# A change to a kernel

A Trainium2 kernel in Tile. Each change is traced through the code before it is run; then its result is given, and at the end why.

## The inputs

From the reference program:

~~~python
D_MODEL = 1024
BATCH = 1
SEQ = 512
DEPTH = 1
D_MIX = D_MODEL
HEAD_DIM = 64
ATTN_HEADS = (D_MIX // 2) // HEAD_DIM
ATTN_DIM = ATTN_HEADS * HEAD_DIM
CONV_DIM = D_MIX - ATTN_DIM
CONV_K = 3
IDX_HEADS = 8
IDX_DIM = 64
IDX_SCALE = (IDX_DIM ** -0.5) * (IDX_HEADS ** -0.5)
TOPK_KEYS_MAX = 256
QUERY_BLOCK = 128
ROPE_THETA = 500000.0
ROPE_DIM = HEAD_DIM // 4
N_EXPERTS = 64
TOP_K_EXPERTS = 8
EXPERT_DIM = 256
SHARED_DIM = 256
ROUTED_SCALE = 2.5
DISPATCH_BLOCK = 128
EPS = 1e-6
IN_SPLITS = (CONV_DIM, CONV_DIM, CONV_DIM, ATTN_DIM, ATTN_DIM, ATTN_DIM,
             IDX_HEADS * IDX_DIM, IDX_DIM, IDX_HEADS)
IN_COLS = sum(IN_SPLITS)
DEPTH_2 = 2
CHUNK = 64
Q_BLOCK = 128
N_MIXERS = 2
N_A = (DEPTH_2 + 1) // 2
N_B = DEPTH_2 // 2
MLA_HEADS = 8
MLA_NOPE = 128
MLA_ROPE = 64
MLA_V = 128
MLA_Q_RANK = 384
MLA_KV_RANK = 256
MLA_IN = MLA_Q_RANK + MLA_KV_RANK + MLA_ROPE
ROPE_THETA_2 = 10000.0
DIFF_HEADS = 8
DIFF_HEAD_DIM = 64
DIFF_V = 2 * DIFF_HEAD_DIM
def setup_inputs(seed=0):
    out = dict(first_inputs(seed))
    for name, value in second_inputs(seed + 1).items():
        if name != "x":
            out[name + "_2"] = value
    return out
def setup_inputs(seed=0):
    import zlib
    import numpy as np
    out = dict(_drawn_inputs(seed))
    spreads = {}
    factors = {'q_norm_g': 8.0,
     'k_norm_g': 8.0,
     'kidx_norm_g': 5.12,
     'mla_g_q_2': 8.0,
     'mla_g_kv_2': 8.0,
     'diff_lam_k1_2': 2.908,
     'diff_lam_q2_2': 56.472,
     'diff_lam_k2_2': 200.0,
     'diff_g_sub_2': 70.75}
    for name, (base, spread) in spreads.items():
        noise = np.random.default_rng([zlib.crc32(name.encode()), seed]).standard_normal(out[name].shape)
        drawn = base * np.exp(spread * noise) if base else spread * noise
        out[name] = __import__('jax').numpy.asarray(drawn.astype(out[name].dtype))
    for name, factor in factors.items():
        out[name] = (out[name] * factor).astype(out[name].dtype)
    return out
~~~

## The kernel

This version passes the check below. Parts that the changes do not touch are left out, as marked.

~~~python
import math
from contextlib import ExitStack, contextmanager
import numpy as np
import concourse.bass as bass
import concourse.tile as tile
from concourse import mybir
from concourse.bass import IndirectOffsetOnAxis
from concourse._compat import with_exitstack
F32 = mybir.dt.float32
F32R = mybir.dt.float32r
BF16 = mybir.dt.bfloat16
I32 = mybir.dt.int32
# ... lines 13 to 19 left out
NT = 4
# ... lines 21 to 60 left out
class _Stream:
    def __init__(self, k, jobs, raw=4, ahead=1):
        self.k, self.jobs = k, jobs
        self.raw, self.ahead = raw, ahead
        self.nd = self.ns = self.ng = 0
# ... lines 66 to 118 left out
    def get(self, joint=False):
        i = self.ng
        self.ng += 1
# ... lines 122 to 156 left out
class _K:
# ... lines 158 to 170 left out
    def slot(self, dt=F32, name="s", shape=None):
        t = self.heap.tile([128, 2048], dt, name=name, tag="h")
        return t
    def ps(self):
        return self.psum.tile([128, 512], F32, name="b", tag="b")
    def sm(self, shape, name, dt=F32, bufs=None):
        return self.small.tile(shape, dt, name=name, bufs=bufs)
# ... lines 178 to 180 left out
    def phase(self):
        with self.tc.tile_pool(name="const", bufs=1) as self.const, self.tc.tile_pool(name="small", bufs=2) as self.small:
# ... lines 183 to 193 left out
        mm(ps, s[0], m[1], start=start, stop=False)
        mm(ps, s[1], m[0], start=False, stop=False)
        mm(ps, s[0], m[0], start=False, stop=stop)
# ... lines 197 to 229 left out
        ps = self.ps()
# ... lines 231 to 242 left out
    def proj(self, hT, nk, tiles, n=512, hook=None, w=None):
        ps = [self.ps() for _ in range(NT)]
# ... lines 245 to 294 left out
        w, ps = self.head.pop(0)
# ... lines 296 to 396 left out
    def heads_T(self, dst, ps, g=None, scale=None):
# ... lines 398 to 675 left out
        ps = self.proj(hT, 8, (0, 4), hook=ada_feed)
# ... lines 677 to 904 left out
    def moe_consts(self):
        nc, V, a, P = self.nc, self.nc.vector, self.a, self.outer
# ... lines 907 to 909 left out
        self.iota_b = P.tile([128, 256], BF16, name="iota_b")
        V.tensor_copy(self.iota_b, io)
        pi = P.tile([128, 1], I32, name="pidi")
        nc.gpsimd.iota(pi, pattern=[[0, 1]], base=0, channel_multiplier=1)
        self.pid = P.tile([128, 1], F32, name="pid")
        V.tensor_copy(self.pid, pi)
        self.before = P.tile([128, 128], BF16, name="before")
        V.tensor_scalar(self.before, self.iota_b[:, :128], self.pid, None, OP.is_gt)
        self.ident_b = P.tile([128, 128], BF16, name="ident_b")
        V.tensor_copy(self.ident_b, self.ident)
        self.ones = P.tile([128, 128], BF16, name="ones")
        V.memset(self.ones, 1.0)
        self.rb = P.tile([128, NE], F32, name="rb")
        self.row(self.rb, a["router_bias"], 0, NE)
        self.tie = P.tile([NE, NE + 1], F32, name="tie")
        tf = tmp[:NE, 384:384 + NE + 1]
        V.tensor_copy(tf[:, :NE], self.iota_b[:NE, :NE])
        V.tensor_copy(tf[:, NE:], self.pid[:NE])
        V.tensor_scalar(self.tie, tf, -1.0, float(FIX), OP.mult, OP.add)
        V.tensor_scalar(self.tie, self.tie, 0.0, float(1 << 17), OP.max, OP.mult)
        V.scalar_tensor_tensor(self.tie, tf, -1.0, self.tie, op0=OP.mult, op1=OP.add)
        V.tensor_scalar(self.tie, self.tie, float(NE - 1), None, OP.add)
        self.evb = P.tile([NE, 2], BF16, name="evb")
        V.tensor_copy(self.evb, self.pid[:NE].to_broadcast([NE, 2]))
        self.slot_row = P.tile([128, 1], F32, name="slot_row")
        V.tensor_scalar(self.slot_row, self.pid, float(S), None, OP.add)
        self.idc = P.tile([128, NT, 3], BF16, name="idc")
        V.tensor_copy(self.idc[:, :, 0], self.pid.to_broadcast([128, NT]))
        for tt in range(NT):
            V.memset(self.idc[:, tt, 1:2], float(tt * 128))
        V.memset(self.idc[:, :, 2:3], 1.0)
        self.acc = self.dram.tile([S + CAP, D], F32, name="acc")
    def moe_pads(self):
        nc, V = self.nc, self.nc.vector
        z = self.t2k()
        V.memset(z, 0.0)
        for i in range(2):
            nc.sync.dma_start(out=self.acc[S:, i * 512:i * 512 + 512], in_=z)
    def moe_cols(self, hT, i, q, ks=range(8)):
        w, n, ps = self.head[i]
        for kc in ks:
            xH, xL = hT(kc)
            self.mm3(ps[:n, q], (w[0][:, kc], w[1][:, kc]), (xH[:, q], xL[:, q]), kc == 0, kc == 7)
    def moe_block(self, hT, h2d, x1d):
        nc, V, a, st = self.nc, self.nc.vector, self.a, self.st
        st.raw, st.ahead = MOE_RAW, 0
        late = slice(256, 512)
        self.moe_cols(hT, 0, late)
        units = self.moe_units()
        blocks = [(ranks, b, rows) for ranks, nb in units for b, rows in enumerate(nb)]
        NB = len(blocks)
        iota_b, pid, before, ident_b, ones = self.iota_b, self.pid, self.before, self.ident_b, self.ones
        rb, tie, evb, slot_row, idc = self.rb, self.tie, self.evb, self.slot_row, self.idc
        ms = self.slot(F32, "ms")
        dummy = self.sm([128, 1], "dummy", bufs=1)
        nc.scalar.activation(dummy, pid, AF.Sigmoid)
        rt = self.t2k()[:NE]
        nc.scalar.activation(rt, self.head[0][2][:NE], AF.Copy)
        st.pump(st.ns)
        st.more()
        acc = self.acc
        Mb = self.const.tile([128, NT, NE], BF16, name="Mb")
        Mp = self.const.tile([128, NT, NE], BF16, name="Mp")
        pos = self.const.tile([128, NT, NE], F32, name="pos")
        pos_b = self.const.tile([128, NT, NE], BF16, name="pos_b")
        g = self.const.tile([128, NT, NE], F32, name="g")
        vals = self.const.tile([128, NT, NE, 3], BF16, name="vals")
        perm_b = self.const.tile([NE, NE], BF16, name="perm_b")
        perm_r = self.const.tile([NE, NE], F32R, name="perm_r")
        self.perm = self.const.tile([1, NE], I32, name="perm")
        ig = self.const.tile([128, NB], I32, name="ig")
        isc = self.const.tile([128, NB], I32, name="isc")
        isc2 = self.const.tile([64, NB], I32, name="isc2")
        gt = self.const.tile([128, NB], F32, name="gt")
        def pack(v, g, tmp):
            rest = g
            for i in range(3):
                V.tensor_copy(v[:, :, :, i], rest)
                if i < 2:
                    r2 = tmp[i]
                    V.tensor_tensor(out=r2, in0=rest, in1=v[:, :, :, i], op=OP.subtract)
                    rest = r2
        def tables(c, ig, is_):
            n = c.shape[1]
            tk = self.sm([128, 8], "tk")[:, :n]
            nv = self.sm([128, 8], "nv")[:, :n]
            V.tensor_tensor(out=tk, in0=c[:, :, 0], in1=c[:, :, 1], op=OP.add)
            V.tensor_scalar(nv, c[:, :, 2], -1.0, 1.0, OP.mult, OP.add)
            V.scalar_tensor_tensor(ig, nv, 4096.0, tk, op0=OP.mult, op1=OP.add)
            V.scalar_tensor_tensor(is_, nv, slot_row, tk, op0=OP.mult, op1=OP.add)
        def gates(c, gt):
            V.tensor_tensor(out=gt, in0=c[:, :, 2], in1=c[:, :, 1], op=OP.add)
            V.tensor_tensor(out=gt, in0=gt, in1=c[:, :, 0], op=OP.add)
        cuts = [0, 2, 4] + list(range(8, NB, 8)) + [NB]
        pend = {}
        masks = {}
# ... lines 1006 to 1012 stand in the diff
                                in0=iota_b[:, None, b * 128:b * 128 + w].to_broadcast([128, NT, w]),
                                in1=pos_b[:, :, r + m:r + m + 1].to_broadcast([128, NT, w]), op=OP.is_equal)
        def cut(i):
            return max(c for c in cuts if c <= i), min(c for c in cuts if c > i)
        def table_step(i):
            lo, hi = cut(i)
            if i == lo:
                pend[0] = self.ps()
            if i not in masks:
                table_mask(i)
# ... lines 1023 to 1029 stand in the diff
                c = self.sm([128, 8, 3], "tc")
# ... lines 1031 to 1037 stand in the diff
            P = masks.pop(i)
            ranks = blocks[i][0]
            r, n = ranks[0], len(ranks)
            o = 32 + (i - lo) * 6
            for tt in range(NT):
                nc.tensor.matmul(ps[:, o:o + 3 * n], P[:, tt], vals[:, tt, r:r + n].rearrange("p n c -> p (n c)"),
                                 start=tt == 0, stop=tt == NT - 1)
        def gate_end(i, ps):
            lo, hi = cut(i)
            n = hi - lo
            c = self.sm([128, 8, 3], "tg")
            src = ps[:, 32:80].rearrange("p (n c) -> p n c", c=6)
            V.tensor_copy(c[:64, :n], src[:64, :n, 0:3])
            x = lo
            while x < hi:
                y = x
                while y < hi and len(blocks[y][0]) == len(blocks[x][0]):
                    y += 1
                s = 3 * (len(blocks[x][0]) - 1)
                V.tensor_copy(c[64:, x - lo:y - lo], src[64:, x - lo:y - lo, s:s + 3])
                x = y
            gates(c[:, :n], gt[:, lo:hi])
        nt = [0]
        def table_upto(n):
            while nt[0] < min(n, NB):
                table_step(nt[0])
                nt[0] += 1
        def gather(x, idx):
            nc.gpsimd.indirect_dma_start(out=x, out_offset=None, in_=h2d,
                                         in_offset=IndirectOffsetOnAxis(ap=idx, axis=0),
                                         bounds_check=S - 1, oob_is_err=False)
        def scatter(o, idx):
            nc.gpsimd.indirect_dma_start(out=acc, out_offset=IndirectOffsetOnAxis(ap=idx, axis=0),
                                         in_=o, in_offset=None, compute_op=OP.add)
        xg = self.tok_tiles("xg")
        ng = [0]
        def gather_upto(n):
            while ng[0] < min(n, NB):
                i = ng[0]
                table_upto(min(c for c in cuts if c > i))
                ranks, _, rows = blocks[i]
                rows += 64 * (len(ranks) - 1)
                gather(xg(i % 4)[:rows], ig[:rows, i:i + 1])
                ng[0] += 1
        te = lambda x: x.rearrange("p (t e) -> p t e", e=NE)
        def route():
            yield 1
            pst = self.ps()
            for tt in range(NT):
                self.tr(pst[:, tt * NE:tt * NE + NE], rt[:, tt * 128:tt * 128 + 128])
            sc, bz, wk, _ = [te(ms[:, i * 256:i * 256 + 256]) for i in range(4)]
            nc.scalar.activation(sc, te(pst[:, :NT * NE]), AF.Sigmoid)
            V.tensor_tensor(out=bz, in0=sc, in1=rb[:, None, :].to_broadcast([128, NT, NE]), op=OP.add)
            m8 = [self.sm([128, 8], "m8", bufs=4) for _ in range(NT)]
            for tt in range(NT):
                V.max(m8[tt], bz[:, tt])
            for tt in range(NT):
                V.match_replace(wk[:, tt], m8[tt], bz[:, tt], -3e38)
            V.tensor_tensor(out=Mb, in0=wk, in1=bz, op=OP.not_equal)
            yield 2
            psc, psm = self.ps(), self.ps()
            for tt in range(NT):
                nc.tensor.matmul(psc[:NE, 0:NE], ones[:, :NE], Mb[:, tt], start=tt == 0, stop=tt == NT - 1)
            for tt in range(NT):
                nc.tensor.matmul(psc[:NE, NE:NE + 2], Mb[:, tt], ones[:, 0:2], start=tt == 0, stop=tt == NT - 1)
            for tt in range(NT):
                nc.tensor.matmul(psm[:NE, tt * 128:tt * 128 + 128], Mb[:, tt], ident_b, start=True, stop=True)
            key = ms[:NE, 1536:1536 + NE + 1]
            V.scalar_tensor_tensor(key, psc[:NE, 0:NE + 1], float(NE), tie, op0=OP.mult, op1=OP.add)
            cm = ms[:NE, 1664:1664 + NE]
            V.tensor_scalar(cm, key[:, :NE], key[:, NE:], None, OP.is_gt)
            rank = self.sm([NE, 1], "rank", bufs=1)
            V.tensor_reduce(rank, cm, AX.X, OP.add)
            V.tensor_scalar(perm_b, iota_b[:NE, :NE], rank, None, OP.is_equal)
            MT = ms[:NE, 1280:1536].bitcast(BF16)
            nc.scalar.activation(MT, psm[:NE], AF.Copy)
            yield 1
            psp = self.ps()
            for tt in range(NT):
                nc.tensor.matmul(psp[:, tt * NE:tt * NE + NE], MT[:, tt * 128:tt * 128 + 128], perm_b,
                                 start=True, stop=True)
            V.tensor_copy(Mp, te(psp[:, :256]))
            psn = self.ps()
            nc.tensor.matmul(psn[:2, 0:NE], evb, perm_b, start=True, stop=True)
            V.tensor_copy(self.perm, psn[0:1, 0:NE])
            st.order = True
            yield 1
            psp = self.ps()
            for tt in range(NT):
                o = psp[:, tt * NE:tt * NE + NE]
                for t2 in range(tt + 1):
                    nc.tensor.matmul(o, before if t2 == tt else ones, Mp[:, t2], start=t2 == 0, stop=t2 == tt)
# ... lines 1130 to 1140 stand in the diff
            s4 = self.sm([128, NT], "gs", bufs=1)
            V.tensor_reduce(s4, gu, AX.X, OP.add)
            r4 = self.sm([128, NT], "gr", bufs=1)
            V.reciprocal(r4, s4)
            for tt in range(NT):
                V.tensor_scalar(gu[:, tt], gu[:, tt], r4[:, tt:tt + 1], 2.5, OP.mult, OP.mult)
            yield 2
            psg = self.ps()
            for tt in range(NT):
                self.tr(psg[:NE, tt * 128:tt * 128 + 128], gu[:, tt])
            gT = self.slot(F32R, "gt")[:NE]
            self.split(gT[:, 0:512], gT[:, 512:1024], psg[:NE])
            yield 1
            psg = self.ps()
            for tt in range(NT):
                for i in range(2):
                    nc.tensor.matmul(psg[:, tt * NE:tt * NE + NE], gT[:, i * 512 + tt * 128:i * 512 + tt * 128 + 128],
# ... lines 1158 to 1170 stand in the diff
                    self.moe_cols(hT, i, late, ks)
                    yield
            _, (_, _, g0), (_, _, g1), (_, _, u0) = self.head
            t = self.slot(F32R, "sht")
            sT = lambda f: (t[:, f * 512:f * 512 + 512], t[:, 1024 + f * 512:1536 + f * 512])
            def act(f, pg, pu):
                sg = self.t2k()
                nc.scalar.activation(sg, pg, AF.Silu)
                V.tensor_tensor(out=sg, in0=sg, in1=pu, op=OP.mult)
                self.split(*sT(f), sg)
            act(0, g0, u0)
            wH, wL = st.get()
            u1 = self.ps()
            for kc in range(8):
                self.mm3(u1, (wH[:, kc], wL[:, kc]), hT(kc), kc == 0, kc == 7)
                if kc % 2:
                    yield
            act(1, g1, u1)
            self.shT = sT
        def shared_down():
            wH, wL = st.get()
            sT = self.shT
            sh = self.slot(F32, "sh")
            for tt in range(NT):
                q = slice(tt * 128, tt * 128 + 128)
                o = sh[:, (tt % 2) * 1024:(tt % 2) * 1024 + 1024]
                for n in range(2):
                    ps = self.ps()
                    c = slice(n * 512, n * 512 + 512)
                    for f in range(2):
                        H, L = sT(f)
                        self.mm3(ps, (H[:, q], L[:, q]), (wH[:, f, c], wL[:, f, c]), f == 0, f == 1)
                    (nc.scalar.copy if n else V.tensor_copy)(o[:, c], ps)
                    if n:
                        nc.scalar.dma_start(out=acc[tt * 128:tt * 128 + 128], in_=o)
                    yield
        for i in range(NT):
            nc.gpsimd.memset(xg(i), 0.0)
        work = shared()
        for j, n in enumerate(route()):
            st.pump(st.ns)
            if j in MORE:
                st.more()
            for _ in range(n):
                next(work, None)
        for _ in work:
            pass
        def xpose(x):
            t = self.slot(F32R, "xet")
            xv = x.rearrange("p (d k) -> p k d", k=8)
            for j in range(2):
                self.trs(t[:, j * 512:j * 512 + 512].rearrange("p (a b) -> p a b", b=128),
                         t[:, 1024 + j * 512:1536 + j * 512].rearrange("p (a b) -> p a b", b=128),
                         [xv[:, 4 * j + i] for i in range(4)])
            r = lambda t: t.rearrange("p (a b) -> p a b", b=128)
            return r(t[:, :1024]), r(t[:, 1024:])
        def up(ps, xT, w, half):
            o = ps.rearrange("p (m n) -> p m n", m=2)
            for kk in range(4):
                kc = 4 * half + kk
                self.mm3(o, (xT[0][:, kc], xT[1][:, kc]), (w[0][:, :, kk], w[1][:, :, kk]), kc == 0, kc == 7)
        def act(sg, ps, rows):
            nc.scalar.activation(sg[rows, :256], ps[rows, :256], AF.Silu)
            V.tensor_tensor(out=sg[rows, 256:], in0=sg[rows, :256], in1=ps[rows, 256:], op=OP.mult)
        def act_t(sg):
            av = sg[:, 256:].rearrange("p (f k) -> p k f", k=2)
            t = self.small.tile([128, 256], F32, name="aet", bufs=4)
            ps = self.ps()
            for f in range(2):
                self.tr(ps[:, f * 128:f * 128 + 128], av[:, f])
            nc.scalar.activation(t, ps[:, :256], AF.Copy)
            return t
        def down(aT, w, gate, o, rows):
            for n in range(2):
                ps = self.ps()
                c = slice(n * 512, n * 512 + 512)
                for f in range(2):
                    nc.tensor.matmul(ps, aT[:, f * 128:f * 128 + 128], w[:, f, c], start=f == 0, stop=f == 1)
                if n:
                    nc.scalar.activation(o[rows, c], ps[rows], AF.Copy, scale=gate[rows])
# ... lines 1251 to 1262 left out
                    xT[b] = xpose(xg(b % 4))
        def acts(u, m, pss):
            ranks, nb = units[u]
            rows = slice(64 * m, 64 * m + 64) if len(ranks) > 1 else slice(0, 128)
            if m == 0:
                sgs[u] = [self.t2k("sg") for _ in nb]
            for sg, ps in zip(sgs[u], pss):
                act(sg, ps, rows)
            if m + 1 == len(ranks):
                ready.append(u)
        def acts_t():
            for u in ready:
                aTs[u] = [act_t(sg) for sg in sgs.pop(u)]
            ready.clear()
        def overflow():
            W = 96
            NB4 = 4
            psq = self.ps()
            for tt in range(NT):
                nc.tensor.matmul(psq[:NE, 0:2], Mp[:, tt], ones[:, 0:2], start=tt == 0, stop=tt == NT - 1)
            nc.tensor.matmul(psq[:NE, 2:4], perm_b, evb, start=True, stop=True)
            cap = self.sm([NE, 1], "cap", bufs=1)
            f2 = self.sm([NE, 1], "cap2", bufs=1)
            V.memset(cap, float(CAPS[0][1]))
            for (e, c0), (_, c1) in zip(CAPS, CAPS[1:]):
                V.tensor_scalar(f2, pid[:NE], float(e), float(c1 - c0), OP.is_ge, OP.mult)
                V.tensor_tensor(out=cap, in0=cap, in1=f2, op=OP.add)
            base = self.sm([NE, NB4], "base", bufs=1)
            for b in range(NB4):
                V.tensor_scalar(base[:, b:b + 1], cap, 128.0 * b, None, OP.add)
            cn = self.sm([NE, 4], "cn", bufs=1)
            V.tensor_copy(cn, psq[:NE, 0:4])
            fl = self.sm([NE, NB4], "fl", bufs=1)
            flb = self.sm([NE, NB4], "flb", BF16, bufs=1)
            V.tensor_tensor(out=fl, in0=cn[:, 0:1].to_broadcast([NE, NB4]), in1=base, op=OP.is_gt)
            V.tensor_copy(flb, fl)
            psf = self.ps()
            nc.tensor.matmul(psf[:NE, 0:NB4], before[:NE, :NE], flb, start=True, stop=True)
            nc.tensor.matmul(psf[:, NB4:2 * NB4], ones[:NE, :], flb, start=True, stop=True)
            tot = self.sm([128, NB4 + 1], "tot", bufs=1)
            V.memset(tot, 0.0)
            for b in range(NB4):
                V.tensor_tensor(out=tot[:, b + 1:b + 2], in0=tot[:, b:b + 1], in1=psf[:, NB4 + b:NB4 + b + 1], op=OP.add)
            pl = self.sm([NE, NB4], "pl", bufs=1)
            V.tensor_tensor(out=pl, in0=tot[:NE, 0:NB4], in1=psf[:NE, 0:NB4], op=OP.add)
            V.scalar_tensor_tensor(pl, fl, -4096.0, pl, op0=OP.mult, op1=OP.add)
            V.tensor_scalar(pl, pl, 4096.0, None, OP.add)
            lst = self.ps()
            tmp = self.slot(F32, "ms")[:NE].bitcast(BF16)
            oh = tmp[:, 0:NB4 * W].rearrange("p (a b) -> p a b", b=W)
            col = tmp[:, 1024:1024 + (NB4 + 2) * 128].rearrange("p (a b) -> p a b", b=128)
            V.tensor_copy(col[:, 0], cn[:, 2:3].to_broadcast([NE, 128]))
            V.tensor_copy(col[:, 1], pid[:NE].to_broadcast([NE, 128]))
            for b in range(NB4):
                V.tensor_scalar(oh[:, b], iota_b[:NE, :W], pl[:, b:b + 1], None, OP.is_equal)
                V.tensor_copy(col[:, 2 + b], base[:, b:b + 1].to_broadcast([NE, 128]))
            for i in range(3):
                for b in range(NB4):
                    nc.tensor.matmul(lst[:, i * W:i * W + W], col[:, i if i < 2 else 2 + b], oh[:, b],
                                     start=b == 0, stop=b == NB4 - 1)
            ll = self.const.tile([128, 3, W + 1], F32, name="ll")
            V.memset(ll, 0.0)
            V.tensor_copy(ll[:, :, 0:W], lst[:, 0:3 * W].rearrange("p (a b) -> p a b", b=W))
            li = self.const.tile([128, 1], I32, name="li")
            nov = self.const.tile([128, 1], I32, name="nov")
            V.tensor_copy(li, ll[:, 0, 0:1])
            V.tensor_copy(nov, tot[:, NB4:])
            self.over = (ll, W), li, nov
        transpose_in(0)
        for i, (op, u, m) in enumerate(ops):
            ranks, nb = units[u]
            if i == 2:
                for _ in shared_down():
                    table_upto(min(nt[0] + 1, 9))
            if i == 40:
                overflow()
            if i > len(ops) - 4:
                st.raw = 3
            if i == len(ops) - 8:
                X = self.tok_tiles("x1")
# ... lines 1343 to 1354 stand in the diff
                    up(ps, xT[b], w, 0)
                acts_t()
                w = st.get(True)
                for b, ps in zip(bs, pss):
                    up(ps, xT[b], w, 1)
                if m + 1 == len(ranks):
                    transpose_in(u + 1)
                    gather_upto(first[min(u + 2, len(units))] + 3)
                acts(u, m, pss)
            else:
                if u in ready:
                    acts_t()
                w = st.get()
                rows = slice(64 * m, 64 * m + 64) if len(ranks) > 1 else slice(0, 128)
                if m == 0:
                    outs[u] = []
                    for _ in nb:
                        if not half:
                            t = self.slot(F32, "eo")
                            half.extend([t[:, 1024:], t[:, :1024]])
                        outs[u].append(half.pop())
                for b, n in enumerate(nb):
                    i = first[u] + b
                    down(aTs[u][b], w, gt[:, i:i + 1], outs[u][b], rows)
                    scatter(outs[u][b][rows][:n], (isc2 if m else isc)[:n, i:i + 1])
        over, li, nov = self.over
        ll, W = over
        nreg = nc.values_load(nov[0:1, 0:1], min_val=0, max_val=W)
        with self.tc.For_i(0, nreg) as _:
            ereg = nc.sync.value_load(li[0:1, 0:1], min_val=0, max_val=NE - 1)
            wt = []
            src = {nm: a[nm][0, bass.ds(ereg, 1)].rearrange("e (p k) n -> p (e k) n", k=k)
                   for nm, k in (("w1", 8), ("w3", 8), ("w2", 2))}
            for i in range(2):
                wv = self.slot(F32, f"ov_{i}")
                v = wv.rearrange("p (m k n) -> p m k n", m=2, n=256)
                for m, nm in enumerate(("w1", "w3")):
                    nc.sync.dma_start(out=v[:, m], in_=src[nm][:, 4 * i:4 * i + 4])
                wt.append(wv)
            wv = self.slot(F32, "ov_w2")
            nc.sync.dma_start(out=wv.rearrange("p (k n) -> p k n", k=2), in_=src["w2"])
            wt.append(wv)
            oe = self.sm([128, NE], "ov_oe", bufs=1)
            V.tensor_scalar(oe, iota_b[:, :NE], ll[:, 1, 0:1], None, OP.is_equal)
            oeb = oe[:, None, :].to_broadcast([128, NT, NE])
            px = self.sm([128, NT], "ov_px", bufs=1)
            gx = self.sm([128, NT, 1], "ov_gx", bufs=1)
            tmp = te(self.t2k()[:, :256])
            V.tensor_tensor(out=tmp, in0=pos, in1=oeb, op=OP.mult)
            V.tensor_reduce(px, tmp, AX.X, OP.add)
            V.tensor_scalar(px, px, ll[:, 2, 0:1], None, OP.subtract)
            tmp = te(self.t2k()[:, :256])
            V.tensor_tensor(out=tmp, in0=g, in1=oeb, op=OP.mult)
            V.tensor_reduce(gx[:, :, 0], tmp, AX.X, OP.add)
# ... lines 1409 to 1415 stand in the diff
                for tt in range(NT):
                    nc.tensor.matmul(ps[:, o:o + 3], P[:, tt], v[:, tt], start=tt == 0, stop=tt == NT - 1)
            ig1 = self.sm([128, 1], "ov_ig", I32, bufs=1)
            is1 = self.sm([128, 1], "ov_is", I32, bufs=1)
            gt1 = self.sm([128, 1], "ov_gt", bufs=1)
            c, cg = self.sm([128, 8, 3], "tc")[:, :1], self.sm([128, 8, 3], "tg")[:, :1]
            V.tensor_copy(c[:, 0], ps[:, 0:3])
            V.tensor_copy(cg[:, 0], ps[:, 3:6])
            tables(c, ig1, is1)
            gates(cg, gt1)
            gather(xg(0), ig1)
            xTe = xpose(xg(0))
            H, L = self.slot(F32R, "wh"), self.slot(F32R, "wl")
            four = lambda t: t.rearrange("p (m k n) -> p m k n", m=2, n=256)
            ps = self.ps()
            for i in range(2):
                self.split(H, L, wt[i])
                up(ps, xTe, (four(H), four(L)), i)
            sg = self.t2k("sg")
            act(sg, ps, slice(0, 128))
            aT = act_t(sg)
            o = wt[0][:, :1024]
            down(aT, wt[2].rearrange("p (k n) -> p k n", k=2), gt1, o, slice(0, 128))
            scatter(o, is1)
            l2 = self.t2k()[:, 0:3 * W + 3].rearrange("p (a b) -> p a b", b=W + 1)
            V.tensor_copy(l2, ll)
            V.tensor_copy(ll[:, :, 0:W], l2[:, :, 1:W + 1])
            V.tensor_copy(li, ll[:, 0, 0:1])
        return X, acc
    def moe_sum(self, X, acc, xT, xd):
        E = self.tok_tiles("ar")
        for tt in range(NT):
            self.nc.sync.dma_start(out=E(tt), in_=acc[tt * 128:tt * 128 + 128])
        def prep(tt):
            V = self.nc.vector
            V.tensor_tensor(out=E(tt), in0=E(tt), in1=self.gate2, op=OP.mult)
            V.tensor_tensor(out=X(tt), in0=X(tt), in1=E(tt), op=OP.add)
            self.nc.scalar.dma_start(out=xd[tt * 128:tt * 128 + 128], in_=X(tt))
            self.to_T1(X, xT, tt)
        return prep
    def ln_rows(self, g, b, l):
        t = self.slot(F32, "lnrow")
        self.row(t[:, :D], g, l * D, D)
        self.row(t[:, D:], b, l * D, D)
        return t[:, :D], t[:, D:]
    def ln_half(self, X, lst, tt, n):
        if n == 0:
            lst[tt] = self.sm([128, 2, 6], "ln_st", bufs=4)
        self.nc.vector.bn_stats(lst[tt][:, n], X(tt)[:, n * 512:n * 512 + 512])
    def ln(self, y, st, g, b):
        V = self.nc.vector
        mv = self.sm([128, 2], "ln_mv")
        V.bn_aggr(mv, st)
        r = self.rsqrt(mv[:, 1:2], 1, 1.0, 1e-5, "ln_r")
        V.scalar_tensor_tensor(y, y, mv[:, 0:1], g, op0=OP.subtract, op1=OP.mult)
        V.scalar_tensor_tensor(y, y, r, b, op0=OP.mult, op1=OP.add)
    def ln_done(self, X, rows, add, out):
        hT, save = out
        lst = {}
        def half(tt, ps, n):
            add(tt, ps, n)
            self.ln_half(X, lst, tt, n)
        def f(tt, *pss):
            for i, ps in enumerate(pss):
                half(tt, ps, 2 - len(pss) + i)
            self.ln(X(tt), lst[tt], *rows)
            if save is not None:
                self.nc.scalar.dma_start(out=save[tt * 128:tt * 128 + 128], in_=X(tt))
            yield
            if hT is not None:
                self.to_T1(X, hT, tt)
            yield self
        return half, f
    def reload(self, d):
        Y = self.tok_tiles("y")
        for tt in range(NT):
            self.nc.scalar.dma_start(out=Y(tt), in_=d[tt * 128:tt * 128 + 128])
        return Y
    def out_start(self, mix, X):
        V = self.nc.vector
# ... lines 1496 to 1927 left out
~~~

## The check

Each version is built for the chip and then run in the instruction-level simulator with its race detector on. The run must end, and the outputs must be finite and agree with the reference within bounds. A version can fail by a data race, a semaphore race, a deadlock, NaN or inf, wrong values, a read of memory that it has not written, or a refusal by the build. The simulator fills memory that was never written with NaN and refuses most reads of bytes that still belong to an earlier tile. Tile gives a tile its slot at its first write; tiles of one tag take their slots in the order in which the code first writes them, while other ready work may be reordered; a deadlock over slots is found when the kernel is built. The race detector takes semaphore waits and drains, with what follows from them, as order. Queue order serves between TensorE's matmuls and transposes, except in the row-tile case below; on another engine it does not order a compute instruction's write after an earlier compute instruction's read, whatever the distance. It also counts as data races, when nothing orders them, two engines on one PSUM bank and 32-partition quadrant, reads included; two matmuls from different row tiles of one tiling mode into one bank and quadrant; and two Pool instructions in which different Q7 cores both read or both write the same 16 partitions, the cores being counted from each operand's start partition. A wait on an engine's compute instruction covers its earlier compute instructions. Most reads of SBUF or PSUM bytes last written under another tensor's name are refused, padding included.

## Change 1, to the kernel above

~~~diff
--- before.py
+++ after.py
@@ -1006,7 +1006,7 @@
         def table_mask(i):
             ranks, b, _ = blocks[i]
             r, n = ranks[0], len(ranks)
-            P = masks[i] = self.small.tile([128, NT, 128], BF16, name="P", bufs=2)
+            P = masks[i] = self.small.tile([128, NT, 128], BF16, name="P", bufs=4)
             for m in range(n):
                 w = 128 // n
                 V.tensor_tensor(out=P[:, :, m * w:m * w + w],
@@ -1023,7 +1023,7 @@
             for tt in range(NT):
                 nc.tensor.matmul(pend[0][:, (i - lo) * 3:(i - lo) * 3 + 3], masks[i][:, tt], idc[:, tt],
                                  start=tt == 0, stop=tt == NT - 1)
-            if lo:
+            if lo > 2:
                 gate_step(i, pend[0])
             if i + 1 == hi:
                 n = hi - lo
@@ -1031,7 +1031,7 @@
                 V.tensor_copy(c[:, :n], pend[0][:, :n * 3].rearrange("p (n c) -> p n c", c=3))
                 tables(c[:, :n], ig[:, lo:hi], isc[:, lo:hi])
                 V.tensor_copy(isc2[:, lo:hi], isc[64:, lo:hi])
-                if lo:
+                if lo > 2:
                     gate_end(i, pend[0])
         def gate_step(i, ps):
             lo, _ = cut(i)
@@ -1130,11 +1130,10 @@
             V.scalar_tensor_tensor(pos, Mp, -4096.0, te(psp[:, :256]), op0=OP.mult, op1=OP.add)
             V.tensor_scalar(pos_b, pos, 4096.0, None, OP.add)
             V.tensor_scalar(pos, pos, 4096.0, None, OP.add)
-            table_mask(0)
-            table_mask(1)
+            for i in range(4):
+                table_mask(i)
             yield 2
-            table_upto(2)
-            gather_upto(2)
+            gather_upto(4)
             V.tensor_scalar(perm_r, iota_b[:NE, :NE], rank, None, OP.is_equal)
             gu = te(ms[:, 1024:1280])
             V.tensor_tensor(out=gu, in0=sc, in1=Mb, op=OP.mult)
@@ -1158,13 +1157,12 @@
                                      perm_r, start=i == 0, stop=i == 1)
             V.tensor_copy(g, te(psg[:, :256]))
             pack(vals, g, (sc, bz))
-            yield 1
-            psg = self.ps()
-            for i in range(2):
-                gate_step(i, psg)
-            gate_end(1, psg)
-            yield 1
-            gather_upto(4)
+        def first_gates():
+            for lo in (0, 2):
+                psg = self.ps()
+                for i in (lo, lo + 1):
+                    gate_step(i, psg)
+                gate_end(lo + 1, psg)
         def shared():
             for i in (1, 2, 3):
                 for ks in (range(4), range(4, 8)):
@@ -1343,12 +1341,15 @@
                 for tt in range(NT):
                     nc.scalar.dma_start(out=X(tt), in_=x1d[tt * 128:tt * 128 + 128])
                 self.mla_consts()
+            if i == 1:
+                first_gates()
             if op == "up":
                 bs = range(first[u], first[u + 1])
-                table_upto(min(nt[0] + 2, ng[0] + 10))
-                for i in range(nt[0], min(nt[0] + 2, ng[0] + 12, NB)):
-                    if i not in masks:
-                        table_mask(i)
+                if i:
+                    table_upto(min(nt[0] + 2, ng[0] + 10))
+                    for i in range(nt[0], min(nt[0] + 2, ng[0] + 12, NB)):
+                        if i not in masks:
+                            table_mask(i)
                 w = st.get(True)
                 pss = [self.ps() for _ in bs]
                 for b, ps in zip(bs, pss):
@@ -1409,7 +1410,7 @@
             vx = self.sm([128, NT, 1, 3], "ov_v", BF16, bufs=1)
             pack(vx, gx, [self.sm([128, NT, 1], "gres", bufs=2) for _ in range(2)])
             ps = self.ps()
-            P = self.small.tile([128, NT, 128], BF16, name="P", bufs=2)
+            P = self.small.tile([128, NT, 128], BF16, name="P", bufs=4)
             for tt in range(NT):
                 V.tensor_scalar(P[:, tt], iota_b[:, :128], px[:, tt:tt + 1], None, OP.is_equal)
             for o, v in ((0, idc), (3, vx[:, :, 0])):
~~~

### Trace

1. The diff, in order.
   - `table_mask`: tag `P` goes from 2 to 4 slots of `[128, NT, 128]` BF16.
   - `table_step`: gate work runs for cuts with `lo > 2`, so cut 2..4 loses it, like cut 0..2.
   - `route`: masks 0 to 3 are made together, then `gather_upto(4)` replaces `table_upto(2)` and `gather_upto(2)`.
   - `route` tail: the gate steps for blocks 0 and 1, two `yield 1` and the later `gather_upto(4)` leave. A new `first_gates` does blocks 0..3 in two `psg` banks of tag `b`.
   - Main loop: `first_gates()` at `i == 1`; the table and mask look-ahead is skipped at `i == 0`.
   - Overflow: its `P` tile also asks for 4 slots.

2. Space. One `P` tile takes 4*128*2 = 1024 bytes per partition, so two more add 2 KiB. The total cannot be formed from the printed lines, and the growth is small.

3. Operands. `first_gates` uses only `gate_step` and `gate_end`, whose forms are unchanged: BF16 matmuls into fp32 PSUM, VectorE copies out, and adds in SBUF. Nothing new for any engine.

4. Tables in `route`. `gather_upto(4)` at i=0 calls `table_upto(2)`: steps 0 and 1 write `pend[0]` columns 0:3 and 3:6, and at 1 `tables` fills `ig[:, 0:2]`. At i=2 it calls `table_upto(4)`: steps 2 and 3 take a new bank and fill `ig[:, 2:4]`. Do the gathers read unwritten indices? No: `ig` columns 0..3 are written before gathers 0..3, and the `xg` tiles are zeroed before `route` runs.

5. Is `vals` needed too early? Steps 0..3 satisfy `lo <= 2`, so no gate matmul touches `vals` before `pack(vals, g, (sc, bz))`. That closes the reason for the `lo > 2` guard.

6. PSUM columns in `first_gates`. For lo=0, blocks 0 and 1 write from columns 32 and 38; for lo=2, `cut` gives lo=2, so blocks 2 and 3 use 32 and 38 of the second bank. `gate_end(lo + 1, psg)` reads `src[:, :2]` and writes `gt[:, 0:2]`, then `gt[:, 2:4]`. For a one-rank block only three of the six columns are written, and s = 0 reads just those. Each group's four matmuls are consecutive on disjoint columns, so a later `start`, which per the Trainium skill's PSUM page clears bits and not data, leaves finished sums alone. Closed.

7. `gt` before use. `down` reads `gt[:, i:i + 1]`. The first op must be an up, because `aTs[0]` comes from an up; `first_gates()` stands at `i == 1`, ahead of any down. Closed.

8. Yields. The list was 1,2,1,1,2,2,1,1,1 (nine) and is now seven. Leftover `shared()` work is drained by `for _ in work`. The values of `MORE` are left out; if 7 or 8 were in it, a `st.more()` would go missing. Nothing can be settled there.

9. Life of the masks. `masks.pop(i)` and the last readers of `P` for blocks 0..3 sit only in `gate_step`. After `route`, P0, P1, P2 and P3 all await those readers, so all four slots are held until the code at `i == 1`. Does anything between `route` and `i == 1` ask for a fifth mask?

10. Trip i=0, op up, u=0, m=0. The `if i:` guard skips `table_upto` and the look-ahead masks. After the second half of `up` come:
   `if m + 1 == len(ranks):` `transpose_in(u + 1)` `gather_upto(first[min(u + 2, len(units))] + 3)`.
   This path is not guarded. With one rank in unit 0, m+1 = 1 = len(ranks), so it is taken.

11. Value of the argument. Each unit has at least one block, so `first[2] >= 2` and the argument is at least 5. With ng=4, gather i=4 runs, and `min(c for c in cuts if c > 4)` is 8, given NB at least 8. So `table_upto(8)` runs steps 4 to 7. Step 4 does `pend[0] = self.ps()` and, as 4 is not in `masks`, `table_mask(4)`: a fifth `P` tile.

12. Is unit 0 a one-rank unit? `moe_units` is left out. `rank` counts the keys larger than an expert's own, and the key is count times NE plus a tie term that lifts the experts below FIX above all others, so rank 0 is expert 0. 512 tokens with 8 experts each over 64 experts average 64 per expert, so rank 0 may well have more than 64. A two-rank unit gives each rank only 64 rows. The first cut of 2 also suits a leading expert of two blocks. A one-rank unit 0 is likely, though not printed. Were it a pair, the call would fall at i=1, after `first_gates`.

13. Can the scheduler slip the gate matmuls ahead and free P0? P4's first write needs a slot. The oldest is P0, released after `gate_step(0, psg)`. That matmul is the first write of `psg`, a tile of tag `b`. Tiles of one tag are first written in code order, and the bank made in `table_step(4)` precedes `psg` in tag `b`.

14. The first write of that bank is the matmul with `masks[4][:, tt]` as operand, so it waits for P4. The ring is: P4 write needs P0's release; that release needs the gate matmul into `psg`; `psg` needs the earlier `pend[0]` bank to be first written; that write reads P4. Free PSUM banks do not help, because the order within the tag is what binds. More ready work elsewhere does not break it either.

15. Comparison with the old order. Before, blocks 0 and 1 were popped in `route`, and blocks 2 and 3 inside their own `table_step`, so `table_mask(4)` found a releasable slot with readers earlier in the code. Moving the readers to `i == 1` and filling all four slots removes that.

16. Other places. From i=1 on, cuts have lo >= 4 and pop each mask within its step, so at most two look-ahead masks are held. In the overflow loop all masks are popped; its `P` matches the tag's new count.

17. Weighing. Data flow, columns and gates close. The remaining fault is the slot cycle at i=0 through the unguarded `gather_upto`, certain on every schedule if unit 0 holds one rank, and found while building. The forecast is a deadlock over tag `P`; the doubt is the unseen unit layout.

Verdict before the run: it deadlocks (chance of passing: 20 in 100).

### Result

The version deadlocked.

~~~text
DeadlockException: Deadlock detected!
Tile P_3792 (needed by I-3793, InstTensorTensor from kernel.py::1012) is waiting for a slot of tag 'P' (without tag= or offset=, a tile's tag is its name) of pool 'small' (bufs=4); all of that tag's slots are held by P_3556, P_3558, P_3560, P_3562.
If the tiles on a line above must be live at the same time, raise bufs= for their tag or give some of them another tag.
  line 1925, in kernel: with tile.TileContext(nc) as tc:
~~~

## Trying a fix

Steps 9 to 14 found it. P_3792 is block 4's mask, requested through the unguarded `gather_upto` at `i == 0`; P_3556, P_3558, P_3560 and P_3562 are masks 0 to 3. Their readers in `first_gates()` must precede that call.

~~~diff
--- before.py
+++ after.py
@@ -1342,6 +1342,4 @@
                     nc.scalar.dma_start(out=X(tt), in_=x1d[tt * 128:tt * 128 + 128])
                 self.mla_consts()
-            if i == 1:
-                first_gates()
             if op == "up":
                 bs = range(first[u], first[u + 1])
@@ -1359,4 +1357,6 @@
                 for b, ps in zip(bs, pss):
                     up(ps, xT[b], w, 1)
+                if i == 0:
+                    first_gates()
                 if m + 1 == len(ranks):
                     transpose_in(u + 1)
~~~

All four masks now have their last reads, and `psg` its first writes, in code ahead of block 4's mask, so the ring is gone; `vals` is already packed and no down has run. Two `psg` banks now come while `pss` is live, each freed by its own `gate_end`. The unseen `MORE`, the PSUM bank count and the extra 2 KiB of `P` remain as risks, though none points to a particular fault. Chance of passing: 80 in 100.

The patched version passed the check.

The run confirms that the slot cycle is gone for the check; the patched version was not run on a chip. The patch cures the fault and keeps the change, but the gates come in trip `i == 0` rather than at `i == 1`. "must precede that call" is too strong: with four slots the readers of one of the four masks ahead of the call would likely do, and so would a fifth slot, as `table_step` from block 4 on pops its own mask.

## Why change 1 failed

The deciding rule comes from the check's description: a tile gets its slot at its first write, and tiles of one tag are first written in code order. Before the change the last readers of masks 0 to 3, the `gate_step` matmuls, stood in `route` or in the block's own `table_step`, so they came ahead of the fifth mask in the code.

On a chip. The build stops while the instructions are being ordered, so no program exists and nothing reaches a chip.

The trace in hindsight. The forecast was right, and by the real cause. Steps 10 and 11 decided it, together with step 9's count of held masks. Recounted, these hold: nine yields become seven, a `P` tile is 1024 bytes, the argument is at least 5.

Step 12 rested on the left-out `moe_units`, and step 11 on the left-out `first` and the unprinted value of NB. The result bears step 12 out: with a pair in unit 0 the call would have come after `first_gates()`, so unit 0 has one rank. Steps 13 and 14, the ring through tag `b`, fit the message, which prints only the `P` side. The `MORE` doubt of step 8 is eased by the patched version, which keeps the seven yields and passes.

To carry over. When a change moves the last readers of a pool tag's tiles to a later point, count the tiles held and look at every call between the old and the new point that can ask for one more, unguarded look-ahead calls included. Then check whether the moved readers wait for the blocked write, for example through data or through a tile of another tag that queues behind one needing that write.
